# A change to a kernel

A Trainium2 kernel in raw Bass. Each change is traced through the code before it is run; then its result is given, and at the end why.

## The inputs

From the reference program:

~~~python
D_MODEL = 1024
BATCH = 1
SEQ = 256
DEPTH = 1
N_META = 16
HEAD_DIM = 64
SWA_Q_HEADS = D_MODEL // (2 * HEAD_DIM)
SWA_KV_HEADS = max(SWA_Q_HEADS // 4, 1)
SWA_GROUP = SWA_Q_HEADS // SWA_KV_HEADS
FOX_HEADS = D_MODEL // (2 * HEAD_DIM)
SWA_Q_W = SWA_Q_HEADS * HEAD_DIM
SWA_KV_W = SWA_KV_HEADS * HEAD_DIM
FOX_W = FOX_HEADS * HEAD_DIM
D_MIX = SWA_Q_W + FOX_W
OFF_QA = SWA_Q_W
OFF_KA = OFF_QA + SWA_KV_W
OFF_VA = OFF_KA + SWA_KV_W
OFF_QB = OFF_VA + FOX_W
OFF_KB = OFF_QB + FOX_W
OFF_VB = OFF_KB + FOX_W
D_PROJ = OFF_VB + FOX_HEADS
WINDOW = 128
BLOCK = 128
N_BUCKETS = 32
MAX_DISTANCE = 128
D_FF = -(-8 * D_MODEL // (3 * 256)) * 256
EPS = 1e-6
NEG_INF = -1e30
ROPE_THETA = 10000.0
NEG_INF_2 = -1e30
SWA_HEADS = 8
SWA_KV_HEADS_2 = 2
SWA_GROUP_2 = SWA_HEADS // SWA_KV_HEADS_2
SWA_HEAD_DIM = 64
SWA_WINDOW = 128
SWA_BLOCK = 128
MLA_HEADS = 8
MLA_Q_RANK = 256
MLA_KV_RANK = 128
MLA_NOPE_DIM = 64
MLA_ROPE_DIM = 32
MLA_V_DIM = 64
MLA_Q_BLOCK = 128
N_MOD = 6
def setup_inputs(seed=0):
    out = dict(first_inputs(seed))
    for name, value in second_inputs(seed + 1).items():
        if name != "x":
            out[name + "_2"] = value
    return out
def setup_inputs(seed=0):
    import zlib
    import numpy as np
    out = dict(_drawn_inputs(seed))
    spreads = {}
    factors = {'sinks': 8.0,
     'b_ada_2': 4.651,
     'swa_sink_2': 8.0,
     'mla_q_norm_2': 8.0,
     'mla_kv_norm_2': 8.0,
     'out_norm_swa_2': 102.644,
     'out_norm_mla_2': 106.204,
     'final_norm_2': 20.724,
     'w_peer_query_2': 5.998,
     'peer_sub_keys_2': 6.145,
     'peer_expert_u_2': 6.957,
     'peer_expert_v_2': 6.133}
    for name, (base, spread) in spreads.items():
        noise = np.random.default_rng([zlib.crc32(name.encode()), seed]).standard_normal(out[name].shape)
        drawn = base * np.exp(spread * noise) if base else spread * noise
        out[name] = __import__('jax').numpy.asarray(drawn.astype(out[name].dtype))
    for name, factor in factors.items():
        out[name] = (out[name] * factor).astype(out[name].dtype)
    return out
~~~

## The kernel

This version passes the check below. Parts that the changes do not touch are left out, as marked.

~~~python
from contextlib import ExitStack
import numpy as np
import concourse.bass as bass
from concourse import mybir
F32 = mybir.dt.float32
F32R = mybir.dt.float32r
BF16 = mybir.dt.bfloat16
U32 = mybir.dt.uint32
ALU = mybir.AluOpType
ACT = mybir.ActivationFunctionType
AX_X = mybir.AxisListType.X
P = 128
D = 1024
DC = D // P
SEQ = 256
META = 16
N1 = SEQ + META
N2 = SEQ
HEADS = 8
# ... lines 20 to 28 left out
NOPE = 64
ROPE = 32
QK = NOPE + ROPE
QR_C = 2
# ... lines 33 to 35 left out
TILE_COLS = [(0, P), (P, P), (2 * P, META)]
RING = 8
HIGHS = 4
LEAD = 3
ADA_FIRST = 24
N_QK1, N_V1, N_OUT, N_QK2, N_V2, N_QUERY, N_SUB = 13, 5, DC, 9, 1, 16, 2
N_FFN, N_DOWN, N_ADA = 2 * FC, FC, 6 * DC
# ... lines 43 to 46 left out
T_DOWN = T_FFN + N_FFN
T_QK2 = T_DOWN + N_DOWN
T_V2 = T_QK2 + N_QK2
T_OUT2 = T_V2 + N_V2
# ... lines 51 to 71 left out
VEC = {}
# ... lines 73 to 86 left out
CONST = {}
# ... lines 88 to 102 left out
def shape_constants():
    out = np.zeros((P, N_CONST), np.float32)
    def put(name, a):
        at, n = CONST[name]
# ... lines 107 to 113 left out
    for dim in (64, 32):
        half = dim // 2
# ... lines 116 to 119 left out
        rot = np.zeros((P, P), np.float32)
# ... lines 121 to 132 left out
    both = np.concatenate([k + P, k], 1)
# ... lines 134 to 141 left out
    for at, n, d0, u0 in (BIAS_OWN, BIAS_PREV, BIAS_META1, BIAS_META0, BIAS_MM):
# ... lines 143 to 145 left out
        if (at, n, d0, u0) in (BIAS_OWN, BIAS_PREV):
# ... lines 147 to 152 left out
def build(nc, x_t, weights, w_ada, cond_row, up_experts, down_experts, small, vectors, w_f, b_f, rel, const, scratch, out):
    ctx = ExitStack()
    with ctx:
        base = -(-nc.sbuf_base // 32) * 32
        top = [0]
        def put(name, shape, at=None, dt=F32):
            cols = int(np.prod(shape[1:]))
            if at is None:
                at = top[0]
# ... lines 162 to 167 left out
        x_high = put("x_high", [P, DC, N1], dt=F32R)
        x_low = put("x_low", [P, DC, N1], dt=F32R)
        resid = put("resid", [P, DC, N1])
        vec = put("vec", [P, N_VEC])
        modv = put("modv", [P, 6 * DC])
        eps = put("eps", [P, 1])
# ... lines 174 to 176 left out
        ones = put("ones", [P, P])
# ... lines 178 to 187 left out
        def cst(name, rows=P):
            at, n = CONST[name]
            return consts[0:rows, at - 2 * P:at - 2 * P + n]
        squares_at = top[0]
        squares = put("squares", [P, DC, N1])
        cond = put("cond", [P, D], top[0] - D)
        rstds = [put(f"rstd{i}", [P, N1]) for i in range(2)]
# ... lines 195 to 202 left out
        lin_out = put("lin_out", [P, DC, N1])
        ffn_at = top[0]
        qk = put("qk", [P, N_QK1, N1])
        k_mla = qk[:, 0:HEADS, 0:N2]
# ... lines 207 to 211 left out
        rope_tmp2 = put("rope_tmp2", [P, DC, N2], score_at)
# ... lines 213 to 222 left out
        normed = put("normed", [P, DC, N1], bias_at)
        rope_q = put("rope_q", [P, 5, N2], bias_at + DC * N1)
        q_mla = put("q_mla", [P, HEADS, N2], bias_at + DC * N1 + 5 * N2)
# ... lines 226 to 243 left out
        hot1 = [put(f"hot1_{at}", [P, 2, GROUP, HALF], at, BF16) for at in (last_keys, late1)]
        gated1 = [put(f"gated1_{at}", [P, 2, 3, GROUP, HALF], at + GROUP * HALF, BF16) for at in (last_keys, late1)]
        hot2 = [put(f"hot2_{at}", [P, 2, GROUP, KEYS], at, BF16) for at in (last_keys + 4 * GROUP * HALF, late2)]
        zeros = put("zeros", [P, 512], late2 + GROUP * KEYS)
        assert GROUP * (4 * HALF + KEYS) <= RING * N2 and 4 * GROUP * HALF <= 4 * N1 and GROUP * KEYS + 512 <= 4 * N1
        psum = ctx.enter_context(nc.psum_tensor("psum", [P, 8, 512], F32))
        bank = [psum[:, b, :] for b in range(8)]
        flat = psum[:, :, :].rearrange("p b n -> p (b n)")
        names = """
            first_landed consts_landed small_landed ones_set bias_summed bias_vec_set bias_vec_stored
            bias_tables_landed bias_flipped bias_taken squared norm_summed rstd_set normed_set
            high_set low_set pool_low_set tile_used x_high_set x_low_set proj_evacuated
            forget_done forget_set forget_exp cum_set cum_turned cum_q_set cum_spread fox_tables_set
# ... lines 257 to 263 stand in the diff
        """.split()
        s = {n: ctx.enter_context(nc.semaphore(n)) for n in names}
        x_landed = [ctx.enter_context(nc.semaphore(f"x_landed{i}")) for i in range(4)]
        landed = [ctx.enter_context(nc.semaphore(f"landed{i}")) for i in range(RING)]
        ada_landed = [ctx.enter_context(nc.semaphore(f"ada_landed{i}")) for i in range(2)]
        cond_landed = ctx.enter_context(nc.semaphore("cond_landed"))
        def vcol(name, j=0):
            at, n = VEC[name]
            assert j < n
            return vec[:, at + j:at + j + 1]
        R_F, R_QK1, R_V1 = 0, 1, 1 + N_QK1
        R_OUT1 = R_V1 + N_V1
        R_DOWN = R_OUT1 + DC
        R_QK2 = R_DOWN + DC
        R_V2 = R_QK2 + N_QK2
        R_OUT2 = R_V2 + N_V2
        R_QUERY = R_OUT2 + DC
# ... lines 281 to 283 left out
        def shape_of(u):
            kind, _, qt = units[u]
            q0, nq = TILE_COLS[qt]
# ... lines 287 to 289 left out
        def key_blocks(u):
# ... lines 291 to 294 left out
            return [(t, TILE_COLS[t][0] - k0, TILE_COLS[t][1]) for t in range(first, last)]
        flips = []
        for src, dst, rows in ((fox1, bias1, P), (fox0, bias0, P), (foxm, biasm, META)):
            src, dst = (a.rearrange("p h k -> p (h k)") for a in (src, dst))
            for c in range(0, src.shape[1], 512):
                n = min(512, src.shape[1] - c)
                flips.append((src[0:rows, c:c + n], dst[0:rows, c:c + n], rows, n))
# ... lines 302 to 305 left out
        def _(sp):
# ... lines 307 to 320 left out
            for q in range(4):
                sp.wait_ge(s["final_set"], q + 1)
                sp.dma_start(out[:, 2 * q:2 * q + 2, :], lin_out[:, 2 * q:2 * q + 2, 0:N2]).then_inc(s["out_stored"], 16)
            sp.wait_ge(s["out_stored"], 4 * 16)
        @block.gpsimd
        def _(pool):
            nc.gpsimd.memset(ones[:, :], 1.0).then_inc(s["ones_set"], 1)
            nc.gpsimd.memset(eps[:, :], EPS).then_inc(s["ones_set"], 1)
            pool.wait_ge(s["norm_summed"], 1)
# ... lines 330 to 335 left out
            def rows(section, nq, nk):
                at, _, _, u0 = section
# ... lines 338 to 356 left out
            def pool_low(t, i=0):
                n = split_of(t)
                pool.wait_ge(s["high_set"], i * RING + n + 1)
                nc.gpsimd.tensor_tensor(ring_low[:, t % RING, :], ring[:, t % RING, :], w_high[:, n % HIGHS, :].bitcast(F32),
                                        ALU.subtract).then_inc(s["pool_low_set"], 1)
# ... lines 362 to 364 left out
            def gate_rows(n, g, b, place):
# ... lines 366 to 368 left out
                nc.gpsimd.tensor_tensor(gated1[place][:, b], hot1[place][:, b].unsqueeze(1).broadcast_to(shape), gates,
                                        ALU.mult).then_inc(s["hot1_gated"], 1)
# ... lines 371 to 397 left out
            nc.gpsimd.memset(ones[:, :], 1.0).then_inc(s["ones_restored"], 1)
        @block.scalar
        def _(act):
            steps = [0]
            def step(ins):
                steps[0] += 1
                ins.then_inc(s["scalar_step"], 1)
            def settle():
                act.wait_ge(s["scalar_step"], steps[0])
            act.dma_start(vec[:, :], vectors).then_inc(s["first_landed"], 16)
            act.dma_start(w_f_sb, w_f).then_inc(s["first_landed"], 16)
            act.dma_start(bf_sb[0:HEADS, :], b_f).then_inc(s["first_landed"], 16)
            act.dma_start(rel_sb[0:BUCKETS, :], rel).then_inc(s["first_landed"], 16)
            act.dma_start(consts[0:BUCKETS, FEW_ROWS - 2 * P:], const[0:BUCKETS, FEW_ROWS:]).then_inc(s["first_landed"], 16)
            def square(src, at, n):
                chunks = src.shape[1]
                nc.scalar.activation(squares[:, at:at + chunks, 0:n], src, ACT.Square).then_inc(s["squared"], 1)
            norms = [0]
# ... lines 416 to 422 stand in the diff
                norms[0] += len(sizes)
            def high(t):
                n = split_of(t)
                act.wait_ge(landed[t % RING], 16 * (t // RING + 1))
                if n >= HIGHS:
                    act.wait_ge(s["tile_used"], tile_of(n - HIGHS) + 1)
                nc.scalar.activation(w_high[:, n % HIGHS, :], ring[:, t % RING, :], ACT.Copy).then_inc(s["high_set"], 1)
# ... lines 430 to 435 left out
            def x_high_pair(src, q, n):
                c = slice(2 * q, 2 * q + 2)
                nc.scalar.activation(x_high[:, c, 0:n], src[:, c, 0:n], ACT.Copy).then_inc(s["x_high_set"], 1)
            def x_highs(src, n, first_normed):
                for q in range(4):
                    if first_normed is not None:
                        act.wait_ge(s["normed_set"], first_normed + q + 1)
                    x_high_pair(src, q, n)
            def evacuate(r, t, dst, src, scale=1.0, more=()):
                high_to(min(t + 1 + LEAD, T_SUB))
                act.wait_ge(s["tile_used"], t + 1)
                ins = nc.scalar.activation(dst, src, ACT.Copy, scale=scale)
                for d, f in more:
                    ins = nc.scalar.activation(d, f, ACT.Copy)
                ins.then_inc(s["proj_evacuated"], 1)
            act.wait_ge(s["ones_set"], 2)
            for q in range(4):
                act.wait_ge(x_landed[q], 16)
                square(resid[:, 2 * q:2 * q + 2, :], 2 * q, N1)
            high_to(LEAD)
            factors(N1, DC)
            x_highs(normed1, N1, 0)
            act.wait_ge(s["forget_done"], 1)
            nc.scalar.activation(f_work[0:HEADS, 0, :], bank[R_F % 4][0:HEADS, 0:N1], ACT.Copy).then_inc(s["proj_evacuated"], 1)
            act.wait_ge(s["forget_set"], 1)
            step(nc.scalar.activation(f_work[0:HEADS, 1, :], f_work[0:HEADS, 0, :], ACT.Abs))
            settle()
            step(nc.scalar.activation(f_work[0:HEADS, 2, :], f_work[0:HEADS, 1, :], ACT.Exp, scale=-1.0))
            settle()
            nc.scalar.activation(f_work[0:HEADS, 1, :], f_work[0:HEADS, 2, :], ACT.Ln, bias=ones[0:HEADS, 0:1]).then_inc(s["forget_exp"], 1)
# ... lines 466 to 470 left out
            for n, (_, dst, rows, cols) in enumerate(flips):
                act.wait_ge(s["bias_flipped"], n + 1)
                nc.scalar.activation(dst, bank[4 + n % 4][0:rows, 0:cols], ACT.Copy).then_inc(s["bias_taken"], 1)
# ... lines 474 to 478 left out
            def exps(u):
# ... lines 480 to 482 left out
                for h in range(4):
                    ins = nc.scalar.activation(score[u % 3][0:nq, h, 0:n], score[u % 3][0:nq, h, 0:n], ACT.Exp,
                                               bias=stats[u % 2][0:nq, 4 + h:5 + h],
# ... lines 486 to 506 left out
            def take_outputs(r0, last_tile):
                for j in range(DC):
                    evacuate(r0 + j, last_tile(j), lin_out[:, j, :], bank[(r0 + j) % 4][:, 0:N1])
                    if j % 2:
                        act.wait_ge(s["proj_evacuated"], r0 + j + 1)
                        square(lin_out[:, j - 1:j + 1, :], j - 1, N1)
            def resid_squares(n, before):
                for q in range(4):
                    act.wait_ge(s["resid_set"], before + q + 1)
                    square(resid[:, 2 * q:2 * q + 2, 0:n], 2 * q, n)
            act.wait_ge(s["cond_moved"], 1)
            take_outputs(R_OUT1, lambda j: T_OUT1 + j)
            factors(N1, DC)
            resid_squares(N1, 0)
            factors(N1, DC)
            x_highs(normed, N1, 4)
            def loop_high(i, t):
# ... lines 524 to 526 left out
                nc.scalar.activation(w_high[:, n % HIGHS, :], ring[:, t % RING, :], ACT.Copy).then_inc(s["high_set"], 1)
            def silu(j, k):
                act.wait_ge(s["tile_used"], j * 2 + T_FFN + 2)
                nc.scalar.activation(silu_sb[:, k, :], bank[2 * k][:, 0:N1], ACT.Silu).then_inc(s["silu_set"], 1)
            def ffn_highs(j, at, k):
                act.wait_ge(s["ffn_act_set"], j + 1)
                nc.scalar.activation(ffn_high[:, at, :], silu_sb[:, k:k + 1, :], ACT.Copy).then_inc(s["ffn_high_set"], 1)
            def silu_pair(i, k):
# ... lines 535 to 541 left out
                if not (unrolled and j == 0):
                    ffn_highs(j - 1, slice(j - 1, j) if unrolled else bass.ds(j - 1, 1), (k - 1) % 4)
# ... lines 544 to 546 left out
                for k in range(4):
                    silu_pair(i, k)
            for k in range(FC % 4):
                silu_pair(FC // 4, k)
            ffn_highs(FC - 1, slice(FC - 1, FC), (FC - 1) % 4)
            next_high[0] = T_DOWN + LEAD
            take_outputs(R_DOWN, lambda j: T_DOWN + (j * FC + FC - 1) // DC)
# ... lines 554 to 589 stand in the diff
                square(mixed[:, 2 * q:2 * q + 2, 0:N2], 2 * q, N2)
            factors(N2, 4, 4)
            x_highs(normed, N2, 10)
            for j in range(DC):
                high_to(T_OUT2 + j + 1 + LEAD)
                if j % 2:
# ... lines 596 to 602 stand in the diff
            for tt in range(2):
                act.wait_ge(s["keys_scored"] if tt == 0 else s["tile_used"], 1 if tt == 0 else T_UP)
                nc.scalar.activation(keys_s[:, tt], flat[:, tt * 2048:(tt + 1) * 2048].rearrange("p (a n) -> p a n", n=P),
                                     ACT.Copy).then_inc(s["keys_evacuated"], 1)
            def gelu(e, at, k):
                act.wait_ge(s["tile_used"], e + T_UP + 1)
                nc.scalar.activation(acts[:, at, :], bank[4 + k][:, 0:N2].unsqueeze(1), ACT.Gelu).then_inc(s["gelu_set"], 1)
            high_to(T_UP + LEAD)
            for e in range(RING):
                high_to(T_UP + e + 1 + LEAD)
                gelu(e, slice(e, e + 1), e % 4)
# ... lines 614 to 624 left out
            nc.scalar.activation(choice_t, flat[:, 0:6 * P].rearrange("p (k n) -> p k n", k=3), ACT.Copy).then_inc(s["choice_t_set"], 1)
            gelus(HALF // RING, KEYS // RING - 1)
            act.wait_ge(s["gates_done"], GROUPS - RING)
            for k in range(RING):
                loop_high(KEYS // RING - 1, T_UP + k + LEAD)
                e = KEYS - RING + k
                gelu(e, slice(e, e + 1), k % 4)
            def picked_high(at, k):
                nc.scalar.activation(x_high[:, k:k + 1, 0:N2], acts[:, at, :], ACT.Copy).then_inc(s["picked_high_set"], 1)
# ... lines 634 to 639 left out
            for e in range(LEAD):
                picked_high(slice(e, e + 1), e % 4)
            down_operands(0, HALF // RING - 1)
            for e in range(HALF - RING, HALF):
                loop_high(0, T_DOWN_E + e + LEAD)
                if e + LEAD < HALF:
                    picked_high(slice(e + LEAD, e + LEAD + 1), (e + LEAD) % 4)
            act.wait_ge(s["gates_used"], 2 * GROUPS)
            for e in range(HALF, HALF + LEAD):
                picked_high(slice(e, e + 1), e % 4)
            down_operands(HALF // RING, KEYS // RING - 1)
            for e in range(KEYS - RING + LEAD, KEYS):
                loop_high(0, T_DOWN_E + e)
                picked_high(slice(e, e + 1), e % 4)
            resid_squares(N2, 8)
            factors(N2, DC)
        @block.tensor
        def _(pe):
            def wait_low(t, i=0):
                a_round = RING if t < T_UP else lows_until(t + RING) - lows_until(t)
                pe.wait_ge(s["pool_low_set" if by_pool(t) else "low_set"], i * a_round + lows_until(t))
            def tile(t):
                wait_low(t)
                return w_high[:, split_of(t) % HIGHS, :], ring_low[:, t % RING, :]
# ... lines 664 to 674 stand in the diff
                for q in range(4):
                    sum_pair(2 * q, range(DC), n)
            def bank_free(r):
                if r >= 4:
                    pe.wait_ge(s["proj_evacuated"], r - 3)
                return bank[r % 4]
            def layer(b, parts, n, new_input=None):
                high, low = parts
                for c in range(DC):
                    if new_input is not None and c % 2 == 0:
                        pe.wait_ge(s["x_low_set"], 4 * new_input + c // 2 + 1)
                    xh, xl = x_high[:, c, 0:n], x_low[:, c, 0:n]
# ... lines 687 to 692 left out
            def natural(r, t, tiles, src):
                b = bank_free(r)
                pe.wait_ge(landed[t % RING], 16 * (t // RING + 1))
                for q, (q0, nq) in enumerate(tiles):
                    for c in range(DC):
                        ins = nc.tensor.matmul(b[0:nq, q * P:(q + 1) * P], src[:, c, q0:q0 + nq], cut_cols(ring[:, t % RING, :], c),
                                               start=(c == 0), stop=(c == DC - 1))
                ins.then_inc(s["tile_used"], 1)
# ... lines 701 to 703 left out
            hot = cst("bucket", BUCKETS)
            nc.tensor.matmul(bank[4][0:HEADS, 0:512], rel_sb[0:BUCKETS, :], hot[:, 0:512], start=True, stop=True)
            nc.tensor.matmul(bank[5][0:HEADS, 0:N_BIAS - 512], rel_sb[0:BUCKETS, :], hot[:, 512:N_BIAS],
                             start=True, stop=True).then_inc(s["bias_summed"], 1)
            for c in range(DC):
                if c % 2 == 0:
                    pe.wait_ge(s["normed_set"], c // 2 + 1)
                ins = nc.tensor.matmul(bank[0][0:HEADS, 0:N1], w_f_sb[:, c, :], normed1[:, c, :], start=(c == 0), stop=(c == DC - 1))
# ... lines 712 to 716 left out
            for n, (src, _, rows, cols) in enumerate(flips):
                if n >= 4:
                    pe.wait_ge(s["bias_taken"], n - 3)
                nc.tensor.matmul(bank[4 + n % 4][0:rows, 0:cols], cst("flip")[0:rows, P - rows:P], src, start=True, stop=True).then_inc(s["bias_flipped"], 1)
            def spread(h):
# ... lines 722 to 724 left out
                nc.tensor.matmul(bank[5 + h % 2][:, 0:N1], sel[:, h, :], f_work[0:HEADS, 5, :], start=True, stop=True).then_inc(s["cum_spread"], 1)
# ... lines 726 to 738 left out
            def scores(u):
# ... lines 740 to 743 left out
                for h in range(4):
                    c, half = 2 * g + h // 2, h % 2
# ... lines 746 to 765 left out
            def attend(u):
# ... lines 767 to 772 left out
                for h in range(4):
                    c, half = 2 * g + h // 2, h % 2
# ... lines 775 to 789 left out
            pe.wait_ge(s["proj_evacuated"], R_OUT1)
            attention(0, len(units1))
            for j in range(DC):
                linear(R_OUT1 + j, T_OUT1 + j, N1, 1 if j == 0 else None)
                if j in (3, 5, 7):
                    sum_pair(j - 3, range(DC), N1)
            sum_pair(DC - 2, range(DC), N1)
            sum_squares(N1)
            def gate_up(i, k):
                for side in range(2):
# ... lines 800 to 803 left out
                    layer(bank[2 * k + side], (w_high[:, split_of(t) % HIGHS, :], ring_low[:, t % RING, :]), N1,
# ... lines 805 to 813 left out
            for j in range(DC):
# ... lines 815 to 819 left out
                    nc.tensor.matmul(b[:, 0:N1], high, ffn_low[:, f, :], start=False, stop=False)
                    ins = nc.tensor.matmul(b[:, 0:N1], low, ffn_high[:, f, :], start=False, stop=(f == FC - 1))
                    if n % DC == DC - 1:
                        ins.then_inc(s["tile_used"], 1)
                if j in (3, 5, 7):
                    sum_pair(j - 3, range(DC), N1)
            sum_pair(DC - 2, range(DC), N1)
# ... lines 827 to 869 stand in the diff
                    sum_pair(j - 3, range(DC), N2)
            sum_pair(DC - 2, range(DC), N2)
            for j in range(N_QUERY):
                linear(R_QUERY + j, T_QUERY + j, N2, 5 if j == 0 else None)
            pe.wait_ge(s["proj_evacuated"], R_QUERY + N_QUERY)
            for k in range(N_SUB):
                t = T_SUB + k
                pe.wait_ge(landed[t % RING], 16 * (t // RING + 1))
            for tt in range(2):
                for a in range(16):
                    ins = nc.tensor.matmul(flat[:, tt * 2048 + a * P:tt * 2048 + (a + 1) * P], query[:, a, tt * P:(tt + 1) * P],
# ... lines 881 to 886 left out
            def up(i, k, base=0):
# ... lines 888 to 891 left out
                layer(bank[4 + k % 4], (w_high[:, split_of(t) % HIGHS, :], ring_low[:, t % RING, :]), N2)
            def gate_matrices(n, b, place, late=False):
# ... lines 894 to 897 left out
                for q in range(GROUP):
                    for part in range(3):
                        ins = nc.tensor.matmul(bank[(4 if late else 0) + b][:, q * HALF:(q + 1) * HALF], hot2[place][:, b, q, :],
# ... lines 901 to 957 left out
        def _(dve):
            steps = [0]
            def step(ins):
                steps[0] += 1
                ins.then_inc(s["vector_step"], 1)
            def settle():
                dve.wait_ge(s["vector_step"], steps[0])
            def normalise(dst, src, gain, chunks, n, factor=rstd):
                for c in chunks:
                    ins = nc.vector.scalar_tensor_tensor(out=dst[:, c, 0:n], in0=src[:, c, 0:n], scalar=vcol(gain[0], gain[1] + c),
                                                         in1=factor[:, 0:n], op0=ALU.mult, op1=ALU.mult)
                return ins
            next_low = [0]
            def low(t):
                n = split_of(t)
                dve.wait_ge(s["high_set"], n + 1)
                nc.vector.tensor_tensor(ring_low[:, t % RING, :], ring[:, t % RING, :], w_high[:, n % HIGHS, :].bitcast(F32),
                                        ALU.subtract).then_inc(s["low_set"], 1)
            def low_to(t):
                while next_low[0] < t:
                    if not (next_low[0] in WHOLE or by_pool(next_low[0])):
                        low(next_low[0])
                    next_low[0] += 1
            def loop_low(i, t):
# ... lines 982 to 985 left out
                nc.vector.tensor_tensor(ring_low[:, t % RING, :], ring[:, t % RING, :], w_high[:, n % HIGHS, :].bitcast(F32),
                                        ALU.subtract).then_inc(s["low_set"], 1)
            def x_low_pair(k, q, src, n):
                dve.wait_ge(s["x_high_set"], 4 * k + q + 1)
                c = slice(2 * q, 2 * q + 2)
                nc.vector.tensor_tensor(x_low[:, c, 0:n], src[:, c, 0:n], x_high[:, c, 0:n].bitcast(F32), ALU.subtract).then_inc(s["x_low_set"], 1)
# ... lines 992 to 997 stand in the diff
                    if q < 4:
                        chunk_pair(q).then_inc(s["normed_set"], 1)
                    if q:
                        x_low_pair(k, q - 1, dst, n)
            def pair(q):
                return range(2 * q, 2 * q + 2)
            next_ada = [0]
            def modulation(n):
                for j in range(next_ada[0], min(next_ada[0] + n, N_ADA)):
# ... lines 1007 to 1012 left out
                    nc.vector.tensor_tensor_reduce(w, w, conds[j >= ADA_FIRST][:, :], 1.0, 0.0, ALU.mult, ALU.add, modv[:, j:j + 1]).then_inc(s["ada_used"], 1)
                next_ada[0] = min(next_ada[0] + n, N_ADA)
            dve.wait_ge(s["first_landed"], 16 * 5)
            low_to(LEAD)
# ... lines 1017 to 1019 left out
            m = cst("bmask", HEADS)
            nc.vector.tensor_tensor(bias_vec[0:HEADS, 0:512], bank[4][0:HEADS, :], m[:, 0:512], ALU.add).then_inc(s["bias_vec_set"], 1)
            nc.vector.tensor_tensor(bias_vec[0:HEADS, 512:N_BIAS], bank[5][0:HEADS, 0:N_BIAS - 512], m[:, 512:N_BIAS],
                                    ALU.add).then_inc(s["bias_vec_set"], 1)
            dve.wait_ge(s["proj_evacuated"], 1)
            nc.vector.tensor_scalar(f_work[0:HEADS, 0, :], f_work[0:HEADS, 0, :], bf_sb[0:HEADS, 0:1], None, ALU.add).then_inc(s["forget_set"], 1)
            step(nc.vector.memset(f_work[0:HEADS, 4, :], 1.0))
            dve.wait_ge(s["forget_exp"], 1)
            step(nc.vector.scalar_tensor_tensor(out=f_work[0:HEADS, 3, :], in0=f_work[0:HEADS, 0, :], scalar=0.0,
                                                in1=f_work[0:HEADS, 1, :], op0=ALU.min, op1=ALU.subtract))
            settle()
            before = None
            for t in (2, 1, 0):
                c0, n = TILE_COLS[t]
                if before is not None:
                    dve.wait_ge(s["cum_set"], 2 - t)
                nc.vector.tensor_tensor_scan(f_work[0:HEADS, 5, c0:c0 + n], f_work[0:HEADS, 4, c0:c0 + n], f_work[0:HEADS, 3, c0:c0 + n],
                                             0.0 if before is None else before, ALU.mult, ALU.add).then_inc(s["cum_set"], 1)
# ... lines 1038 to 1047 left out
            for h in range(HEADS):
# ... lines 1049 to 1054 left out
                nc.vector.scalar_tensor_tensor(out=foxm[0:META, h, :], in0=b[0:META, 2 * P:N1], scalar=cum_q[0:META, 2, h:h + 1],
                                               in1=cst("causalm", META), op0=ALU.add, op1=ALU.add).then_inc(s["fox_tables_set"], 1)
                if h % 2:
                    modulation(2)
            def add_bias(u):
# ... lines 1060 to 1062 left out
                src = psum[0:nq, 0:4, 0:nk]
# ... lines 1064 to 1066 left out
                if has_sink(u):
                    at = VEC["sinks1" if kind == 0 else "sinks2"][0] + 4 * g
# ... lines 1069 to 1084 left out
                nc.vector.tensor_scalar(st[0:nq, 4:8], st[0:nq, 0:4], -1.0, None, ALU.mult).then_inc(s["max_set"], 1)
            def divide(u):
# ... lines 1087 to 1091 left out
                nc.vector.tensor_tensor(score[u % 3][0:nq, :, 0:nk], score[u % 3][0:nq, :, 0:nk],
                                        st[0:nq, 12:16].unsqueeze(2).broadcast_to([nq, 4, nk]), ALU.mult).then_inc(s["probs_set"], 1)
            def take_mixed(u):
# ... lines 1095 to 1098 left out
                nc.vector.tensor_copy(mixed[:, c:c + 2, q0:q0 + nq],
                                      bank[7][:, 0:2 * P].rearrange("p (c q) -> p c q", q=P)[:, :, 0:nq]).then_inc(s["mixed_set"], 1)
# ... lines 1101 to 1110 left out
            def add_normed(gain):
                for q in range(5):
                    if q < 4:
                        step(normalise(lin_out, lin_out, (gain, 0), pair(q), N1))
                    if q:
                        dve.wait_ge(s["vector_step"], steps[0] - (q < 4))
                        c = slice(2 * q - 2, 2 * q)
                        nc.vector.tensor_tensor(resid[:, c, :], resid[:, c, :], lin_out[:, c, :], ALU.add).then_inc(s["resid_set"], 1)
# ... lines 1119 to 1125 left out
            layer_input(2, lambda q: normalise(normed, resid, ("pre_ffn", 0), pair(q), N1))
            def ffn_lows(j, at, k):
                dve.wait_ge(s["ffn_high_set"], j + 1)
                nc.vector.tensor_tensor(ffn_low[:, at, :], silu_sb[:, k:k + 1, :], ffn_high[:, at, :].bitcast(F32), ALU.subtract).then_inc(s["ffn_low_set"], 1)
            def gate_pair(i, k):
# ... lines 1131 to 1135 left out
                nc.vector.tensor_tensor(silu_sb[:, k, :], silu_sb[:, k, :], bank[2 * k + 1][:, 0:N1], ALU.mult).then_inc(s["ffn_act_set"], 1)
                if not (unrolled and j == 0):
                    ffn_lows(j - 1, slice(j - 1, j) if unrolled else bass.ds(j - 1, 1), (k - 1) % 4)
# ... lines 1139 to 1147 left out
            ffn_lows(FC - 1, slice(FC - 1, FC), (FC - 1) % 4)
            next_low[0] = T_DOWN + LEAD
            while next_low[0] < T_QK2 + LEAD:
                low_to(next_low[0] + 1)
# ... lines 1152 to 1154 left out
            step(nc.vector.tensor_tensor(modv[:, :], modv[:, :], vec[:, b0:b0 + 6 * DC], ALU.add))
            settle()
            for k in (1, 4):
                ins = nc.vector.tensor_scalar(modv[:, k * DC:(k + 1) * DC], modv[:, k * DC:(k + 1) * DC], 1.0, None, ALU.add)
            step(ins)
            dve.wait_ge(s["rstd_set"], 4)
            add_normed("post_ffn")
            def modulate(n, scale_at):
                for c in range(DC):
                    nc.vector.scalar_tensor_tensor(out=normed[:, c, 0:N2], in0=resid[:, c, 0:N2],
                                                   scalar=modv[:, scale_at + c:scale_at + c + 1],
# ... lines 1166 to 1202 stand in the diff
            for j in range(DC):
                r = R_OUT2 + j
                low_to(T_OUT2 + j + 1 + LEAD)
                dve.wait_ge(s["tile_used"], T_OUT2 + j + 1)
                ins = nc.vector.scalar_tensor_tensor(out=resid[:, j, 0:N2], in0=bank[r % 4][:, 0:N2], scalar=modv[:, 2 * DC + j:2 * DC + j + 1],
                                                     in1=resid[:, j, 0:N2], op0=ALU.mult, op1=ALU.add)
# ... lines 1209 to 1215 stand in the diff
            before_gates = T_UP + HALF - RING + LEAD
            def relief(columns):
                since[0] += columns + 60
                if since[0] > PACE and next_low[0] < before_gates:
                    since[0] -= PACE
                    low_to(next_low[0] + 1)
            def top16(src, other, values, where, n):
                for a in range(n):
                    step(nc.vector.max(values[:, a, 0:8], src[:, a, :]))
                    relief(src.shape[2])
                settle()
                for a in range(n):
                    step(nc.vector.max_index(where[:, a, 0:8].bitcast(U32), values[:, a, 0:8], src[:, a, :]))
                    relief(src.shape[2])
                for a in range(n):
                    step(nc.vector.match_replace(other[:, a, :], values[:, a, 0:8], src[:, a, :], LOWEST))
                    relief(src.shape[2])
                settle()
                for a in range(n):
                    step(nc.vector.max(values[:, a, 8:16], other[:, a, :]))
                    relief(src.shape[2])
                settle()
                for a in range(n):
                    step(nc.vector.max_index(where[:, a, 8:16].bitcast(U32), values[:, a, 8:16], other[:, a, :]))
                    relief(src.shape[2])
                settle()
            grid = [P, HEADS, TOPK, TOPK]
            iota16 = iota[:, 0:TOPK].unsqueeze(1).unsqueeze(1).broadcast_to(grid)
            dve.wait_ge(s["keys_evacuated"], 2)
            for tt in range(2):
                top16(keys_s[:, tt], spare, top_v, top_i, 16)
                step(nc.vector.tensor_copy(top_if[:, :, :], top_i[:, :, :].bitcast(U32)))
                tv = top_v[:, :, :].rearrange("p (h a) k -> p h a k", a=2)
                step(nc.vector.tensor_tensor(cand[:, :, :].rearrange("p h (a b) -> p h a b", b=TOPK),
                                             tv[:, :, 0, :].unsqueeze(3).broadcast_to(grid),
                                             tv[:, :, 1, :].unsqueeze(2).broadcast_to(grid), ALU.add))
                settle()
# ... lines 1253 to 1280 left out
            nc.vector.tensor_tensor(exps, exps, gate_sum[:, :].unsqueeze(2).broadcast_to([P, 2 * HEADS, TOPK]), ALU.mult).then_inc(s["gates_ready"], 1)
# ... lines 1282 to 1301 left out
            def apply_gates(n, g, b, first, late=0):
                dve.wait_ge(s["gates_done"], n + 1)
                a = acts[:, first:first + HALF, bass.ds(g * GROUP, GROUP)]
                nc.vector.tensor_tensor(a, a, bank[4 * late + b][:, 0:GROUP * HALF].rearrange("p (t n) -> p n t", n=HALF), ALU.mult).then_inc(s["gates_used"], 1)
# ... lines 1306 to 1326 left out
            def picked_low(e, at, k):
                dve.wait_ge(s["picked_high_set"], e + 1)
                nc.vector.tensor_tensor(x_low[:, k:k + 1, 0:N2], acts[:, at, :], x_high[:, k:k + 1, 0:N2].bitcast(F32),
                                        ALU.subtract).then_inc(s["picked_low_set"], 1)
# ... lines 1331 to 1371 left out
            for q in range(4):
                normalise(lin_out, resid, ("final", 0), pair(q), N2).then_inc(s["final_set"], 1)
# ... lines 1374 to 1428 left out
~~~

## The check

Each version is built for the chip and then run in the instruction-level simulator with its race detector on. The run must end, and the outputs must be finite and agree with the reference within bounds. A version can fail by a data race, a semaphore race, a deadlock, NaN or inf, wrong values, a read of memory that it has not written, or a refusal by the build. The simulator fills memory that was never written with NaN and refuses most reads of bytes that still belong to an earlier tile.

## Change 1, to the kernel above

~~~diff
--- before.py
+++ after.py
@@ -257,7 +257,7 @@
             cond_set cond_moved ada_used
             scores_done scores_read max_set exp_done probs_set probs_turned probs_t_set
             attended mixed_set modulated resid_set silu_set ffn_act_set ffn_high_set ffn_low_set
-            rot_done rope_set k_rope_set mla_up_done mla_up_set
+            shifted_set rot_done rope_set k_rope_set mla_up_done mla_up_set
             keys_scored keys_evacuated topk_set gate_exp_set gates_ready choice_turned choice_t_set
             gate_parts_set hot1_set hot2_set hot1_gated ones_restored gates_done gates_used gelu_set zeros_set
             picked_high_set picked_low_set final_set out_stored vector_step scalar_step
@@ -416,7 +416,7 @@
             def factors(n, *sizes):
                 for m, chunks in enumerate(sizes):
                     act.wait_ge(s["norm_summed"], norms[0] + m + 1)
-                    step(nc.scalar.activation(rstds[m][:, 0:n], bank[7 - m][:, 0:n], ACT.Ln, bias=eps[:, 0:1], scale=1.0 / (chunks * P)))
+                    step(nc.scalar.activation(rstds[m][:, 0:n], bank[7][:, m * N2:m * N2 + n], ACT.Ln, bias=eps[:, 0:1], scale=1.0 / (chunks * P)))
                 settle()
                 for m in range(len(sizes)):
                     nc.scalar.activation(rstds[m][:, 0:n], rstds[m][:, 0:n], ACT.Exp, scale=-0.5).then_inc(s["rstd_set"], 1)
@@ -554,36 +554,43 @@
             factors(N1, DC)
             resid_squares(N2, 4)
             factors(N2, DC)
-            def add_shift(n, at):
-                for q in range(5):
-                    if q < 4:
-                        for c in (2 * q, 2 * q + 1):
-                            act.wait_ge(s["modulated"], n * DC + c + 1)
-                            step(nc.scalar.activation(normed[:, c, 0:N2], normed[:, c, 0:N2], ACT.Identity,
-                                                      bias=modv[:, at + c:at + c + 1]))
-                    if q:
-                        act.wait_ge(s["scalar_step"], steps[0] - (2 if q < 4 else 0))
-                        x_high_pair(normed, q - 1, N2)
-            add_shift(0, 0)
+            def shifted(dst, c, at):
+                return nc.scalar.activation(dst, normed[:, c, 0:N2], ACT.Identity, bias=modv[:, at + c:at + c + 1])
+            def shifted_highs(n, at):
+                for c in range(DC):
+                    act.wait_ge(s["modulated"], n * DC + c + 1)
+                    ins = shifted(x_high[:, c, 0:N2], c, at)
+                    if c % 2:
+                        ins.then_inc(s["x_high_set"], 1)
+            shifted_highs(0, 0)
             for j in range(N_QK2):
                 r = R_QK2 + j
                 evacuate(r, T_QK2 + j, qk[:, j, 0:N2], bank[r % 4][:, 0:N2], scale=0.125 if j < 4 else 1.0)
+                if j < DC:
+                    shifted(lin_out[:, j, 0:N2], j, 0).then_inc(s["shifted_set"], 1)
+                if j == 6:
+                    act.wait_ge(s["proj_evacuated"], r + 1)
+                    square(qk[:, 5:7, 0:N2], 0, N2)
+                if j == 7:
+                    act.wait_ge(s["proj_evacuated"], r + 1)
+                    square(qk[:, 7:8, 0:N2], 2, N2)
+            factors(N2, QR_C, 1)
             b = bank[R_V2 % 4][:, 0:2 * P].rearrange("p (t n) -> p t n", n=P)
             evacuate(R_V2, T_V2, v_nat[:, 0:2, 0:P], b)
-            act.wait_ge(s["proj_evacuated"], R_QK2 + N_QK2)
-            square(qk[:, 5:7, 0:N2], 0, N2)
-            square(qk[:, 7:8, 0:N2], 2, N2)
-            factors(N2, QR_C, 1)
-            act.wait_ge(s["mla_up_done"], 1)
-            nc.scalar.activation(q_mla[0:QK, :, :], flat[0:QK, 0:HEADS * N2].rearrange("p (h n) -> p h n", n=N2),
-                                 ACT.Copy, scale=float(QK) ** -0.5).then_inc(s["mla_up_set"], 1)
-            act.wait_ge(s["mla_up_done"], 2)
+            def heads(half):
+                return slice(4 * half, 4 * half + 4), flat[:, 1024 * half:1024 * (half + 1)].rearrange("p (h n) -> p h n", n=N2)
+            for half in range(2):
+                h, src = heads(half)
+                act.wait_ge(s["mla_up_done"], half + 1)
+                nc.scalar.activation(q_mla[0:QK, h, :], src[0:QK], ACT.Copy, scale=float(QK) ** -0.5).then_inc(s["mla_up_set"], 1)
+            act.wait_ge(s["mla_up_done"], 3)
             nc.scalar.activation(v_nat[:, 0:2, P:P + HEADS * DH],
                                  flat[:, 2048:3072].rearrange("p (t n) -> p t n", n=512), ACT.Copy).then_inc(s["mla_up_set"], 1)
-            act.wait_ge(s["mla_up_done"], 3)
             act.wait_ge(s["rope_set"], 2)
-            nc.scalar.activation(k_mla[0:NOPE, :, :], flat[0:NOPE, 0:HEADS * N2].rearrange("p (h n) -> p h n", n=N2),
-                                 ACT.Copy).then_inc(s["mla_up_set"], 1)
+            for half in range(2):
+                h, src = heads(half)
+                act.wait_ge(s["mla_up_done"], half + 4)
+                nc.scalar.activation(k_mla[0:NOPE, h, :], src[0:NOPE], ACT.Copy).then_inc(s["mla_up_set"], 1)
             attention(len(units1), len(units))
             act.wait_ge(s["mixed_set"], len(units))
             for q in range(4):
@@ -596,7 +603,7 @@
                     act.wait_ge(s["proj_evacuated"], R_OUT2 + j + 1)
                     square(resid[:, j - 1:j + 1, 0:N2], j - 1, N2)
             factors(N2, DC)
-            add_shift(1, 3 * DC)
+            shifted_highs(1, 3 * DC)
             for j in range(N_QUERY):
                 r = R_QUERY + j
                 evacuate(r, T_QUERY + j, query[:, j, :], bank[r % 4][:, 0:N2])
@@ -664,11 +671,11 @@
             def cut_cols(a, c):
                 return a[:, c * P:(c + 1) * P]
             squared = [0]
-            def sum_pair(at, of, n, b=7, width=2):
+            def sum_pair(at, of, n, col=0, width=2):
                 squared[0] += 1
                 pe.wait_ge(s["squared"], squared[0])
                 for c in range(at, at + width):
-                    ins = nc.tensor.matmul(bank[b][:, 0:n], ones[:, :], squares[:, c, 0:n], start=(c == of[0]), stop=(c == of[-1]))
+                    ins = nc.tensor.matmul(bank[7][:, col:col + n], ones[:, :], squares[:, c, 0:n], start=(c == of[0]), stop=(c == of[-1]))
                 if c == of[-1]:
                     ins.then_inc(s["norm_summed"], 1)
             def sum_squares(n):
@@ -827,43 +834,51 @@
             sum_squares(N2)
             for j in range(N_QK2):
                 linear(R_QK2 + j, T_QK2 + j, N2, 3 if j == 0 else None)
-            natural(R_V2, T_V2, TILE_COLS[0:2], normed)
+                if j == 6:
+                    pe.wait_ge(s["proj_evacuated"], R_QK2 + 5)
+                    for c in range(5):
+                        ins = nc.tensor.matmul(flat[:, 2048 + c * N2:2048 + (c + 1) * N2], cst("rot64"), qk[:, c, 0:N2], start=True, stop=True)
+                    ins.then_inc(s["rot_done"], 1)
             sum_pair(0, range(QR_C), N2)
-            sum_pair(2, range(2, 3), N2, 6, 1)
-            pe.wait_ge(s["proj_evacuated"], R_OUT2)
-            for j in range(5):
-                ins = nc.tensor.matmul(flat[:, j * N2:(j + 1) * N2], cst("rot64"), qk[:, j, 0:N2], start=True, stop=True)
-            ins.then_inc(s["rot_done"], 1)
-            nc.tensor.matmul(bank[4][:, 0:N2], cst("rot32"), qk[:, 8, 0:N2], start=True, stop=True).then_inc(s["rot_done"], 1)
+            sum_pair(2, range(2, 3), N2, N2, 1)
+            pe.wait_ge(s["shifted_set"], DC)
+            natural(R_V2, T_V2, TILE_COLS[0:2], lin_out)
+            pe.wait_ge(s["proj_evacuated"], R_V2)
+            nc.tensor.matmul(bank[6][:, N2:2 * N2], cst("rot32"), qk[:, 8, 0:N2], start=True, stop=True).then_inc(s["rot_done"], 1)
             w_q = small_sb[:, 0:QR_C * HEADS * QK].rearrange("p (c n) -> p c n", c=QR_C)
             w_kv = small_sb[:, QR_C * HEADS * QK:2560].rearrange("p (h n) -> p h n", h=HEADS)
             pe.wait_ge(s["small_landed"], 16)
+            pe.wait_ge(s["proj_evacuated"], R_OUT2)
+            pe.wait_ge(s["normed_set"], 9)
+            for half in range(2):
+                for h in range(4 * half, 4 * half + 4):
+                    for c in range(QR_C):
+                        ins = nc.tensor.matmul(flat[0:QK, h * N2:(h + 1) * N2], w_q[:, c, h * QK:(h + 1) * QK], normed[:, c, 0:N2],
+                                               start=(c == 0), stop=(c == QR_C - 1))
+                ins.then_inc(s["mla_up_done"], 1)
             pe.wait_ge(s["rope_set"], 1)
-            pe.wait_ge(s["normed_set"], 9)
-            for h in range(HEADS):
-                for c in range(QR_C):
-                    ins = nc.tensor.matmul(flat[0:QK, h * N2:(h + 1) * N2], w_q[:, c, h * QK:(h + 1) * QK], normed[:, c, 0:N2],
-                                           start=(c == 0), stop=(c == QR_C - 1))
-            ins.then_inc(s["mla_up_done"], 1)
-            pe.wait_ge(s["rope_set"], 2)
             pe.wait_ge(s["normed_set"], 10)
             for t in range(2):
                 ins = nc.tensor.matmul(bank[4 + t][:, :], normed[:, 2, t * P:(t + 1) * P], w_kv[:, :, NOPE:NOPE + DH], start=True, stop=True)
             ins.then_inc(s["mla_up_done"], 1)
-            pe.wait_ge(s["mla_up_set"], 1)
-            for h in range(HEADS):
-                ins = nc.tensor.matmul(flat[0:NOPE, h * N2:(h + 1) * N2], w_kv[:, h, 0:NOPE], normed[:, 2, 0:N2], start=True, stop=True)
-            ins.then_inc(s["mla_up_done"], 1)
-            pe.wait_ge(s["mla_up_set"], 3)
+            for half in range(2):
+                pe.wait_ge(s["mla_up_set"], half + 1)
+                for h in range(4 * half, 4 * half + 4):
+                    ins = nc.tensor.matmul(flat[0:NOPE, h * N2:(h + 1) * N2], w_kv[:, h, 0:NOPE], normed[:, 2, 0:N2], start=True, stop=True)
+                ins.then_inc(s["mla_up_done"], 1)
             rot = cst("rot32")[0:QK, 0:QK]
-            for h in range(HEADS):
-                ins = nc.tensor.matmul(flat[0:QK, h * N2:(h + 1) * N2], rot, q_mla[0:QK, h, :], start=True, stop=True)
-            ins.then_inc(s["rot_done"], 1)
-            pe.wait_ge(s["rope_set"], 3)
+            for half in range(2):
+                pe.wait_ge(s["mla_up_set"], half + 3)
+                for h in range(4):
+                    at = 2048 * (1 - half) + h * N2
+                    ins = nc.tensor.matmul(flat[0:QK, at:at + N2], rot, q_mla[0:QK, 4 * half + h, :], start=True, stop=True)
+                ins.then_inc(s["rot_done"], 1)
+            pe.wait_ge(s["mla_up_set"], 5)
+            pe.wait_ge(s["rope_set"], 4)
             pe.wait_ge(s["k_rope_set"], 1)
             attention(len(units1), len(units))
             for q in range(4):
-                sum_pair(2 * q, range(0, 4) if q < 2 else range(4, 8), N2, 7 if q < 2 else 6)
+                sum_pair(2 * q, range(0, 4) if q < 2 else range(4, 8), N2, 0 if q < 2 else N2)
             for j in range(DC):
                 linear(R_OUT2 + j, T_OUT2 + j, N2, 4 if j == 0 else None)
                 if j in (3, 5, 7):
@@ -992,6 +1007,13 @@
             def x_lows(k, src, n):
                 for q in range(4):
                     x_low_pair(k, q, src, n)
+            def shifted_lows(k, at):
+                for c in range(DC):
+                    dve.wait_ge(s["x_high_set"], 4 * k + c // 2 + 1)
+                    ins = nc.vector.scalar_tensor_tensor(out=x_low[:, c, 0:N2], in0=normed[:, c, 0:N2], scalar=modv[:, at + c:at + c + 1],
+                                                         in1=x_high[:, c, 0:N2].bitcast(F32), op0=ALU.add, op1=ALU.subtract)
+                    if c % 2:
+                        ins.then_inc(s["x_low_set"], 1)
             def layer_input(k, chunk_pair, dst=normed):
                 n = N1 if k < 3 else N2
                 for q in range(5):
@@ -1166,37 +1188,43 @@
                                                    in1=rstd[:, 0:N2], op0=ALU.mult, op1=ALU.mult).then_inc(s["modulated"], 1)
             dve.wait_ge(s["rstd_set"], 5)
             modulate(0, DC)
-            x_lows(3, normed, N2)
-            low_to(T_OUT2 + LEAD)
+            shifted_lows(3, 0)
+            low_to(T_QK2 + 7)
             cos, sin = (cst(n).unsqueeze(1).broadcast_to([P, 5, N2]) for n in ("cos64", "sin64"))
             dve.wait_ge(s["proj_evacuated"], R_QK2 + 5)
             step(nc.vector.tensor_tensor(rope_q[:, 0:5, :], qk[:, 0:5, 0:N2], cos, ALU.mult))
+            low_to(T_QK2 + 8)
             dve.wait_ge(s["rot_done"], 1)
-            step(nc.vector.tensor_tensor(rope_tmp2[:, 0:5, :], flat[:, 0:5 * N2].rearrange("p (a n) -> p a n", n=N2), sin, ALU.mult))
+            step(nc.vector.tensor_tensor(rope_tmp2[:, 0:5, :], flat[:, 2048:2048 + 5 * N2].rearrange("p (a n) -> p a n", n=N2), sin, ALU.mult))
+            low_to(T_QK2 + N_QK2)
             settle()
             nc.vector.tensor_tensor(rope_q[:, 0:5, :], rope_q[:, 0:5, :], rope_tmp2[:, 0:5, :], ALU.add).then_inc(s["rope_set"], 1)
-            dve.wait_ge(s["rope_set"], 1)
-            rr = slice(NOPE, QK)
-            dve.wait_ge(s["rot_done"], 2)
-            step(nc.vector.tensor_tensor(rope_tmp2[rr, 0, :], bank[4][rr, 0:N2], cst("sin32")[rr, :], ALU.mult))
-            step(nc.vector.tensor_tensor(rope_tmp2[rr, 1, :], qk[rr, 8, 0:N2], cst("cos32")[rr, :], ALU.mult))
-            settle()
-            nc.vector.tensor_tensor(rope_tmp2[rr, 5, :], rope_tmp2[rr, 0, :], rope_tmp2[rr, 1, :], ALU.add).then_inc(s["rope_set"], 1)
-            dve.wait_ge(s["rope_set"], 2)
             dve.wait_ge(s["rstd_set"], 6)
             normalise(normed, qk[:, 5:7, :], ("q_norm", 0), range(QR_C), N2).then_inc(s["normed_set"], 1)
             dve.wait_ge(s["rstd_set"], 7)
             nc.vector.scalar_tensor_tensor(out=normed[:, 2, 0:N2], in0=qk[:, 7, 0:N2], scalar=vcol("kv_norm"), in1=rstds[1][:, 0:N2],
                                            op0=ALU.mult, op1=ALU.mult).then_inc(s["normed_set"], 1)
+            dve.wait_ge(s["rope_set"], 1)
+            rr = slice(NOPE, QK)
+            dve.wait_ge(s["rot_done"], 2)
+            step(nc.vector.tensor_tensor(rope_tmp2[rr, 0, :], bank[6][rr, N2:2 * N2], cst("sin32")[rr, :], ALU.mult))
+            step(nc.vector.tensor_tensor(rope_tmp2[rr, 1, :], qk[rr, 8, 0:N2], cst("cos32")[rr, :], ALU.mult))
+            settle()
+            nc.vector.tensor_tensor(rope_tmp2[rr, 5, :], rope_tmp2[rr, 0, :], rope_tmp2[rr, 1, :], ALU.add).then_inc(s["rope_set"], 1)
+            dve.wait_ge(s["rope_set"], 2)
             dve.wait_ge(s["normed_set"], 10)
             nc.vector.tensor_copy(k_mla[rr, :, :], rope_tmp2[rr, 5:6, :].broadcast_to([ROPE, HEADS, N2])).then_inc(s["k_rope_set"], 1)
-            cos, sin = (cst(n)[rr, :].unsqueeze(1).broadcast_to([ROPE, HEADS, N2]) for n in ("cos32", "sin32"))
             dve.wait_ge(s["k_rope_set"], 1)
-            dve.wait_ge(s["rot_done"], 3)
-            step(nc.vector.tensor_tensor(rope_tmp2[rr, :, :], flat[rr, 0:HEADS * N2].rearrange("p (a n) -> p a n", n=N2), sin, ALU.mult))
-            step(nc.vector.tensor_tensor(q_mla[rr, :, :], q_mla[rr, :, :], cos, ALU.mult))
-            settle()
-            nc.vector.tensor_tensor(q_mla[rr, :, :], q_mla[rr, :, :], rope_tmp2[rr, :, :], ALU.add).then_inc(s["rope_set"], 1)
+            for half in range(2):
+                h = slice(4 * half, 4 * half + 4)
+                cos, sin = (cst(n)[rr, :].unsqueeze(1).broadcast_to([ROPE, 4, N2]) for n in ("cos32", "sin32"))
+                dve.wait_ge(s["rot_done"], half + 3)
+                step(nc.vector.tensor_tensor(q_mla[rr, h, :], q_mla[rr, h, :], cos, ALU.mult))
+                src = flat[rr, 2048 * (1 - half):2048 * (1 - half) + 1024].rearrange("p (a n) -> p a n", n=N2)
+                step(nc.vector.tensor_tensor(rope_tmp2[rr, h, :], src, sin, ALU.mult))
+                settle()
+                nc.vector.tensor_tensor(q_mla[rr, h, :], q_mla[rr, h, :], rope_tmp2[rr, h, :], ALU.add).then_inc(s["rope_set"], 1)
+            low_to(T_OUT2 + LEAD)
             attention(len(units1), len(units))
             dve.wait_ge(s["rstd_set"], 9)
             layer_input(4, lambda q: normalise(normed, mixed, ("out_norm", 0), pair(q), N2, rstds[q // 2]))
@@ -1209,7 +1237,7 @@
                 ins.then_inc(s["proj_evacuated"], 1)
             dve.wait_ge(s["rstd_set"], 10)
             modulate(1, 4 * DC)
-            x_lows(5, normed, N2)
+            shifted_lows(5, 3 * DC)
             low_to(T_UP + LEAD)
             since = [0]
             PACE = 1700
~~~

### Trace

1. The hunks in order.
- Names: adds semaphore `shifted_set`.
- `factors`: reads `bank[7][:, m*N2:m*N2+n]` instead of `bank[7-m]`.
- Scalar: `shifted_highs` writes `x_high` from the unshifted `normed`; `shifted` writes `lin_out`; squares move into the evacuate loop; `factors` precedes the V2 evacuation; `q_mla` and `k_mla` copies go in halves.
- Scalar: second `shifted_highs(1, 3*DC)`.
- `sum_pair`: always bank 7, with a column offset.
- PE: rot64 goes to `flat[2048:3328]`, rot32 to `bank[6][:, 256:512]`; `natural` reads `lin_out`; up-projections and q rotation in halves; `mla_up_done` and `mla_up_set` count to 5, `rot_done` and `rope_set` to 4.
- Vector: `shifted_lows`; rope work reordered; `low_to` split up.

2. Banks. `flat` has 512 columns per bank. Rot64 covers 2048..3328: banks 4, 5 and bank 6 columns 0:256. Rot32 covers bank 6 columns 256:512. The q and k halves use 0:1024 (banks 0, 1) and 1024:2048 (banks 2, 3). The q rotation puts half 0 at 2048 (banks 4, 5) and half 1 at 0 (banks 0, 1). Each of these matmul outputs is 256 columns inside one bank; with m=0 and n=272 the range 0:272 fits bank 7.

3. Do two sums in bank 7 destroy each other? The Trainium skill, page "PSUM — Partial Sum Buffer", says a starting matmul clears the written-bits of the bank, not its data. Group `range(QR_C)` ends at c=1 before the group at column 256 starts; `range(0,4)` likewise ends before `range(4,8)`. The first sum's data survives.

4. Does ScalarE read bank 7 while TensorE writes it? In `factors(N2, QR_C, 1)`, m=0 waits for `norm_summed` 6 and reads columns 0:256. The count: `rstd_set` 5 precedes `modulate(0, DC)`, and 6, 7 follow. PE's second group waits only `pe.wait_ge(s["squared"], squared[0])`, for the square of chunk 7, which ScalarE issues before `factors`. So after the matmul that raises `norm_summed` to 6, PE issues the matmul into `bank[7][:, 256:512]` with no wait on any scalar counter that follows the Ln. The Ln waits for 6, not 7. The read of columns 0:256 and the write of columns 256:512 are unordered, on all 128 partitions of one bank. The same PSUM page states that two engines on one bank and quadrant collide even at disjoint columns. Before the change the second sum went to bank 6, so this pair is new.

5. `factors(N2, 4, 4)`. The Ln for m=0 waits for `norm_summed` 8; the pairs q=2, 3 write columns 256:512 after `squared` waits only, and all four squares precede `factors` on ScalarE. Four fp32 matmuls are unordered against the Ln: the same conflict, wider.

6. Bank 6, rot32 against the vector read of rot64. PE writes `bank[6][:, N2:2*N2]` after `shifted_set` 8, the waits in `natural`, and `proj_evacuated` R_V2. The vector read of `flat[:, 2048:3328]` includes bank 6 columns 0:256, after `rot_done` 1. Is the read ordered before the write? PE learns vector progress through `low_set` in `tile`. `low_to(T_QK2+8)` (tile 7) precedes the read; `low_to(T_QK2+N_QK2)` (tile 8) follows it. Linear j=8 waits for the low of tile T_QK2+8, which VectorE issues after the read; the PSUM page calls that queue strict FIFO. If that tile is neither in `WHOLE` nor `by_pool`, this is the ordering; those definitions are left out. The placement gives a chain through `low_set`, without a direct wait on `vector_step`.

7. Is bank 4..6 free for rot64 at j==6? Their earlier users include attention and the feed-forward banks, all behind `x_low_set` of input 3 and the residual chain. `proj_evacuated` R_QK2+5 means r=R_QK2+4 is evacuated, so qk chunks 0..4 are written.

8. `normed` and `lin_out`. `modulate` writes `normed[:, c]`, `modulated` c+1 gates the scalar read. `shifted_lows` waits `x_high_set` 4·3+c//2+1 = 13..16; four increments come from odd c; the matching `x_low_set` also gets four. Its read of `normed` follows through that wait. `shifted(lin_out…)` at j=0..7 comes after `tile_used`, hence after `add_normed` finished reading `lin_out`. VectorE overwrites `normed[:, 0:2]` after `rstd_set` 6; that Exp follows `settle()` on Ln steps issued after all eight `shifted` reads. `normed[:, 2]` waits for 7. `natural` reads `lin_out` only after `shifted_set` 8. For k=5 the experts read `x_high`/`x_low`; whether an omitted line reads a shifted `normed` is not printed.

9. `squares`. At j==6 the wait is `proj_evacuated` r+1, covering chunks 5, 6; at j==7 chunk 7. PE's earlier `sum_squares(N2)` precedes the linears whose `tile_used` the evacuations waited on.

10. Deadlock? PE j=6 needs evacuation 4: needs tile 4 only. PE j=7 needs low 7: VectorE needs `proj_evacuated` R_QK2+5 and the high of tile 7, issued by `high_to(t+1+LEAD)` at j=4. PE j=8 needs low 8, after `rot_done` 1, given at j=6. `sum_pair` needs squares from j=6, 7. `factors` needs only the sums, which precede `natural`. The low tiles up to T_OUT2+LEAD come later and are needed only after attention. No cycle appears.

11. MLA counts. `mla_up_done`: q halves 1, 2; v 3; k halves 4, 5. `mla_up_set`: q 1, 2; v 3; k 4, 5. The q matmuls wait `proj_evacuated` R_OUT2 = R_V2+1, so banks 0..3 are free. The v matmuls into banks 4, 5 wait `rope_set` 1, after the rot64 read. K half h waits `mla_up_set` h+1, the q copy of the same banks. Rotation half 0 waits 3 (v copied out of banks 4, 5); half 1 waits 4 (k half 0 copied out of banks 0, 1). VectorE reads banks 4, 5 at `rot_done` 3 and banks 0, 1 at 4, while ScalarE may read banks 2, 3: different banks.

12. `k_mla` aliases `qk[:, 0:8]`. Rows 0:64 are written after `rope_set` 2 and `mla_up_done` 4, behind `normed_set` 10. Rows 64:96 follow `normed_set` 10. `rope_tmp2[rr, h]` is rewritten after `k_rope_set` 1. Attention waits `mla_up_set` 5, `rope_set` 4. `mla_up_done`, `mla_up_set`, `rot_done`, `rope_set` and `k_rope_set` each have one producing engine.

13. Legality. ScalarE writing F32R `x_high` with an Identity and pointer bias, and the vector op with one dtype of scalar and SBUF inputs at partition 0, break no stated rule.

14. Weighing. Counts, aliases and values close. The open fault is step 4: the Ln on bank 7 columns 0:256 and the matmul on columns 256:512 lack any ordering on every schedule; step 5 repeats it. The Trainium skill does not say whether the detector tracks whole banks, but the check names bank conflicts as races. Step 6 is a lesser, possible one. The forecast is a data race on bank 7.

Verdict before the run: it fails with a data race (chance of passing: 35 in 100).

### Result

The version failed with a data race.

~~~text
PsumBankConflict: PSUM bank conflict (core 0): Activation READ(psum) and the earlier PE WRITE(psum) both use PSUM bank 7, partitions 0-31, and nothing orders them: the earlier instruction is PE instruction #2742 and engine Activation is only synchronized with PE instructions through #2741.
Prior Instruction I-5050 :  PE Matmult wait:S[squared]>=22 out=[dt.float32@psum_set+3840:[[4096, 128], [1, 256]]] in=[dt.float32@squares_66_set+544:[[2176, 128], [1, 256]], dt.float32@ones_60_set:[[128, 128], [1, 128]]] start_tensor_calc=True stop_tensor_calc=True tile_size=(128, 128) tile_position=(0, 0)  update:S[norm_summed]++1
Current Instruction I-1470 : ACT Activation wait:S[norm_summed]>=6 out=[dt.float32@rstd0_68_set:[[272, 128], [1, 256]]] in=[dt.float32@psum_set+3584:[[4096, 128], [1, 256]], dt.float32@eps_57_set:[[1, 128], [1, 1]], 0.00390625, 0] func=ActivationFunctionType.Ln  update:S[scalar_step]++1
~~~

## Trying a fix

Step 4 found this fault: I-1470 is the Ln at offset 3584, scale 1/256, waiting for 6; I-5050 writes 3840 and raises `norm_summed` afterwards. Step 5 repeats it. Every Ln must await all sums. Step 6's bank 6 sharing, reliant on unprinted definitions, gets an explicit wait.

~~~diff
--- before.py
+++ after.py
@@ -416,5 +416,5 @@
             def factors(n, *sizes):
                 for m, chunks in enumerate(sizes):
-                    act.wait_ge(s["norm_summed"], norms[0] + m + 1)
+                    act.wait_ge(s["norm_summed"], norms[0] + len(sizes))
                     step(nc.scalar.activation(rstds[m][:, 0:n], bank[7][:, m * N2:m * N2 + n], ACT.Ln, bias=eps[:, 0:1], scale=1.0 / (chunks * P)))
                 settle()
@@ -845,4 +845,5 @@
             natural(R_V2, T_V2, TILE_COLS[0:2], lin_out)
             pe.wait_ge(s["proj_evacuated"], R_V2)
+            pe.wait_ge(s["rope_set"], 1)
             nc.tensor.matmul(bank[6][:, N2:2 * N2], cst("rot32"), qk[:, 8, 0:N2], start=True, stop=True).then_inc(s["rot_done"], 1)
             w_q = small_sb[:, 0:QR_C * HEADS * QK].rearrange("p (c n) -> p c n", c=QR_C)
~~~

The first Ln now waits for 7, and for 9 in the `(4, 4)` call, so both sums are complete before bank 7 is read. All squares precede `factors`, and both sums precede `natural`, so no cycle arises. The wait for `rope_set` 1 orders the bank 6 read before rot32; VectorE reaches that increment needing only `rot_done` 1. A hidden fault in left-out lines or in the reordered rope work remains the main risk. Chance of passing: 83 in 100.

The patched version passed the check.

In each call with two sums the wait now holds every Ln until both are written, and the run reported no conflict; the patched version was not run on a chip. This cures the fault and gives up overlap between the first Ln and the second sum. The bank 6 wait, untested alone, may be spare order and makes the later `rope_set` 1 wait redundant. "needing only `rot_done` 1" is false: VectorE also awaits `proj_evacuated` R_QK2 + 5 and the `low_to` tiles. That both sums precede `natural` holds for the first call only: in the `(4, 4)` call they follow it on PE, and no cycle arises because they wait only for squares that ScalarE issues before `factors`.

## Why change 1 failed

The rule comes from the run's report and from the Trainium skill, page "PSUM — Partial Sum Buffer": two engines on one bank and quadrant collide even at disjoint columns. Before the change `bank[7 - m]` gave the second sum its own bank, so a wait counted per m was enough. By that page a chip would be harmed too when the accesses overlap: an error status and possibly wrong reads (not run).

The trace in hindsight. The forecast before the run was right, and step 4, which decided it, holds. Step 14's doubt whether the detector tracks whole banks is settled: it reported a conflict between disjoint columns. Step 14's remark that the check names bank conflicts as races is not borne out by the printed check, which lists data races without mentioning banks.

Step 5's conflict was not reported by the failing run; the patched version orders that pair as well. Step 6 rested on the left-out `WHOLE` and `by_pool`, so whether its `low_set` chain orders the read stays open. The patched version adds a direct wait, and no run shows whether that wait was needed. Steps 7 and 8 also leaned on left-out lines, and step 13 closed on the absence of a rule; the patched version keeps the lines they judged and passes.

To carry over. When two results share a PSUM bank and quadrant, even in different columns, check that each access by one engine is ordered, in either direction, against every access by another engine to that bank and quadrant. A read that waits only for the write of its own columns is not ordered against a later write to the other columns, unless a wait, directly or through a chain, orders that write after the read.
